# Rework of the RWKV-7 scan preparation: scaled receptance moved to GpSimd through per-row exponential buffers, bonus projection moved into the first chunk

A Trainium2 kernel in raw Bass, reviewed for correctness before it was run.

## The reference

~~~python
import math
import jax, jax.numpy as jnp
from jax import lax
import numpy as np
D_MODEL = 1024
BATCH = 1
SEQ = 512
DEPTH = 1
CHUNK = 64
Q_BLOCK = 128
MLA_HEADS = 8
MLA_NOPE = 64
MLA_ROPE = 32
MLA_V = 64
MLA_Q_RANK = 384
MLA_KV_RANK = 256
ROPE_THETA = 10000.0
RWKV_HEADS = 8
RWKV_HEAD = 64
RWKV_WIDTH = RWKV_HEADS * RWKV_HEAD
DECAY_RANK = 64
AAA_RANK = 64
GATE_RANK = 128
GN_EPS = 64e-5
N_GROUPS = 4
EXPERTS_PER_GROUP = 8
N_EXPERTS = N_GROUPS * EXPERTS_PER_GROUP
TOP_K_IN_GROUP = 2
EXPERT_FF = 256
RMS_EPS = 1e-6
N_BRANCHES = 2
NEG_INF = -1e30
MLA_IN = MLA_Q_RANK + MLA_KV_RANK + MLA_ROPE
RWKV_IN = 3 * RWKV_WIDTH + DECAY_RANK + AAA_RANK + GATE_RANK
GATE_IN = N_BRANCHES * D_MODEL
IN_WIDTH = MLA_IN + RWKV_IN + GATE_IN
IN_SPLITS = (MLA_Q_RANK, MLA_Q_RANK + MLA_KV_RANK, MLA_IN, MLA_IN + RWKV_IN)
RWKV_SPLITS = (RWKV_WIDTH, 2 * RWKV_WIDTH, 3 * RWKV_WIDTH, 3 * RWKV_WIDTH + DECAY_RANK, 3 * RWKV_WIDTH + DECAY_RANK + AAA_RANK)
kernel_name = 'hybrid_mla_rwkv7_hmoe_block'
def _rmsnorm(x, g):
    xf = x.astype(jnp.float32)
    y = xf * lax.rsqrt(jnp.mean(xf * xf, axis=-1, keepdims=True) + RMS_EPS)
    return (y * g.astype(jnp.float32)).astype(x.dtype)
def _modulate(x, g, shift, scale):
    return _rmsnorm(x, g) * (1.0 + scale) + shift
def _rope_tables(positions):
    inv_freq = jnp.power(ROPE_THETA, -jnp.arange(0, MLA_ROPE, 2, dtype=jnp.float32) / MLA_ROPE)
    ang = positions.astype(jnp.float32)[..., None] * inv_freq
    return jnp.cos(ang), jnp.sin(ang)
def _apply_rope(x, cos, sin):
    xf = x.astype(jnp.float32)
    x1, x2 = jnp.split(xf, 2, axis=-1)
    return jnp.concatenate([x1 * cos - x2 * sin, x2 * cos + x1 * sin], axis=-1).astype(x.dtype)
def _mla_branch(cq, ckv, kr, cos, sin, g_cq, w_uq, g_ckv, w_ukv):
    b, s, _ = cq.shape
    q = (_rmsnorm(cq, g_cq) @ w_uq).reshape(b, s, MLA_HEADS, MLA_NOPE + MLA_ROPE)
    kv = (_rmsnorm(ckv, g_ckv) @ w_ukv).reshape(b, s, MLA_HEADS, MLA_NOPE + MLA_V)
    q_nope, q_rope = q[..., :MLA_NOPE], q[..., MLA_NOPE:]
    k_nope, v = kv[..., :MLA_NOPE], kv[..., MLA_NOPE:]
    q_rope = _apply_rope(q_rope, cos[:, :, None, :], sin[:, :, None, :])
    k_rope = _apply_rope(kr, cos, sin)
    scale = 1.0 / math.sqrt(MLA_NOPE + MLA_ROPE)
    outs = []
    for qb in range(s // Q_BLOCK):
        q0, k_end = qb * Q_BLOCK, (qb + 1) * Q_BLOCK
        scores = (jnp.einsum('bqhd,bkhd->bhqk', q_nope[:, q0:k_end], k_nope[:, :k_end])
                  + jnp.einsum('bqhr,bkr->bhqk', q_rope[:, q0:k_end], k_rope[:, :k_end]))
        scores = scores.astype(jnp.float32) * scale
        q_chunk = (q0 + jnp.arange(Q_BLOCK)) // CHUNK
        k_chunk = jnp.arange(k_end) // CHUNK
        mask = k_chunk[None, :] <= q_chunk[:, None]
        scores = jnp.where(mask, scores, NEG_INF)
        p = jax.nn.softmax(scores, axis=-1).astype(v.dtype)
        outs.append(jnp.einsum('bhqk,bkhd->bqhd', p, v[:, :k_end]))
    return jnp.concatenate(outs, axis=1).reshape(b, s, MLA_HEADS * MLA_V)
def _token_shift(z, mu):
    z_prev = jnp.pad(z, ((0, 0), (1, 0), (0, 0)))[:, :-1]
    return z + (z_prev - z) * mu
def _rwkv7_step(state, inp):
    r, w, k, v, kk, a = inp
    sa = jnp.einsum('bhvk,bhk->bhv', state, -kk)
    state = state * w[:, :, None, :] + sa[..., None] * (kk * a)[:, :, None, :] + v[..., None] * k[:, :, None, :]
    y = jnp.einsum('bhvk,bhk->bhv', state, r)
    return state, y
def _rwkv7_branch(zr, mu_shift, w_decay_up, decay_bias, w_a_up, a_bias, w_g_up, k_k, k_a, r_k, lnx_w, lnx_b):
    b, s, _ = zr.shape
    zs = _token_shift(zr, mu_shift).astype(jnp.float32)
    r, k, v, wd, ad, gd = jnp.split(zs, RWKV_SPLITS, axis=-1)
    w_log = -jax.nn.softplus(-(decay_bias + jnp.tanh(wd) @ w_decay_up)) - 0.5
    decay = jnp.exp(-jnp.exp(w_log))
    a = jax.nn.sigmoid(a_bias + ad @ w_a_up)
    g = jax.nn.sigmoid(gd) @ w_g_up
    def heads(t):
        return t.reshape(b, s, RWKV_HEADS, RWKV_HEAD)
    kk = heads(k * k_k)
    kk = kk / jnp.maximum(jnp.sqrt(jnp.sum(kk * kk, axis=-1, keepdims=True)), 1e-12)
    k = k * (1.0 + (a - 1.0) * k_a)
    r_h, k_h, v_h, w_h, a_h = heads(r), heads(k), heads(v), heads(decay), heads(a)
    xs = (jnp.swapaxes(r_h, 0, 1), jnp.swapaxes(w_h, 0, 1), jnp.swapaxes(k_h, 0, 1),
          jnp.swapaxes(v_h, 0, 1), jnp.swapaxes(kk, 0, 1), jnp.swapaxes(a_h, 0, 1))
    state0 = jnp.zeros((b, RWKV_HEADS, RWKV_HEAD, RWKV_HEAD), jnp.float32)
    _, y = lax.scan(_rwkv7_step, state0, xs)
    y = jnp.swapaxes(y, 0, 1)
    mean = jnp.mean(y, axis=-1, keepdims=True)
    var = jnp.mean(jnp.square(y - mean), axis=-1, keepdims=True)
    y = ((y - mean) * lax.rsqrt(var + GN_EPS)).reshape(b, s, RWKV_WIDTH) * lnx_w + lnx_b
    bonus = jnp.sum(r_h * k_h * r_k, axis=-1, keepdims=True) * v_h
    out = (y + bonus.reshape(b, s, RWKV_WIDTH)) * g
    return out.astype(zr.dtype)
def _hier_moe(h, w_rg, b_rg, w_re, b_re, w_gate, w_up, w_down):
    b, s, d = h.shape
    hf = h.reshape(b * s, d)
    g_logits = (hf @ w_rg).astype(jnp.float32) + b_rg.astype(jnp.float32)
    g_sel = jnp.argmax(g_logits, axis=-1)
    p_sel = jnp.max(jax.nn.softmax(g_logits, axis=-1), axis=-1, keepdims=True)
    e_logits = ((hf @ w_re).astype(jnp.float32) + b_re.astype(jnp.float32)).reshape(-1, N_GROUPS, EXPERTS_PER_GROUP)
    e_in_group = jnp.einsum('tge,tg->te', e_logits, jax.nn.one_hot(g_sel, N_GROUPS, dtype=jnp.float32))
    top_vals, top_idx = lax.top_k(e_in_group, TOP_K_IN_GROUP)
    weights = p_sel * jax.nn.softmax(top_vals, axis=-1)
    expert_id = g_sel[:, None] * EXPERTS_PER_GROUP + top_idx
    combine = jnp.einsum('tke,tk->te', jax.nn.one_hot(expert_id, N_EXPERTS, dtype=jnp.float32), weights).astype(h.dtype)
    y = jnp.zeros_like(hf)
    for e in range(N_EXPERTS):
        act = jax.nn.silu(hf @ w_gate[e]) * (hf @ w_up[e])
        y = y + combine[:, e:e + 1] * (act @ w_down[e])
    return y.reshape(b, s, d)
def _hybrid_layer(x, c, cos, sin, w_ada, b_ada, g_pre_mix, g_post_mix, g_pre_ffn, g_post_ffn,
                  w_in, g_cq, w_uq, g_ckv, w_ukv, w_o_mla, mu_shift, w_decay_up, decay_bias,
                  w_a_up, a_bias, w_g_up, k_k, k_a, r_k, lnx_w, lnx_b, w_o_rwkv, w_out,
                  w_router_group, b_router_group, w_router_expert, b_router_expert,
                  w_exp_gate, w_exp_up, w_exp_down):
    mod = jax.nn.silu(c) @ w_ada + b_ada
    shift1, scale1, gate1, shift2, scale2, gate2 = jnp.split(mod[:, None, :], 6, axis=-1)
    h = _modulate(x, g_pre_mix, shift1, scale1)
    z = h @ w_in
    cq, ckv, kr, zr, gate_logits = jnp.split(z, IN_SPLITS, axis=-1)
    o_mla = _mla_branch(cq, ckv, kr, cos, sin, g_cq, w_uq, g_ckv, w_ukv) @ w_o_mla
    o_rwkv = _rwkv7_branch(zr, mu_shift, w_decay_up, decay_bias, w_a_up, a_bias, w_g_up,
                           k_k, k_a, r_k, lnx_w, lnx_b) @ w_o_rwkv
    gate_a, gate_b = jnp.split(jax.nn.sigmoid(gate_logits), 2, axis=-1)
    y = (gate_a * o_mla + gate_b * o_rwkv) @ w_out
    x = x + gate1 * _rmsnorm(y, g_post_mix)
    h = _modulate(x, g_pre_ffn, shift2, scale2)
    y = _hier_moe(h, w_router_group, b_router_group, w_router_expert, b_router_expert,
                  w_exp_gate, w_exp_up, w_exp_down)
    return x + gate2 * _rmsnorm(y, g_post_ffn)
def setup_inputs(seed: int = 0) -> dict:
    key = jax.random.key(seed)
    ks = iter(jax.random.split(key, 40))
    L, D = DEPTH, D_MODEL
    def nrm(shape, scale):
        return jax.random.normal(next(ks), shape, jnp.float32) * scale
    def gain(shape):
        return 1.0 + nrm(shape, 0.02)
    x = nrm((BATCH, SEQ, D), 1.0)
    c = nrm((BATCH, D), 1.0)
    offsets = jax.random.randint(next(ks), (BATCH, 1), 0, 256, dtype=jnp.int32) * CHUNK
    positions = (offsets + jnp.arange(SEQ, dtype=jnp.int32)[None, :]).astype(jnp.int32)
    return {
        'x': x, 'c': c, 'positions': positions,
        'w_ada': nrm((L, D, 6 * D), 0.5 * D ** -0.5),
        'b_ada': nrm((L, 6 * D), 0.02),
        'g_pre_mix': gain((L, D)), 'g_post_mix': gain((L, D)),
        'g_pre_ffn': gain((L, D)), 'g_post_ffn': gain((L, D)),
        'w_in': nrm((L, D, IN_WIDTH), D ** -0.5),
        'g_cq': gain((L, MLA_Q_RANK)),
        'w_uq': nrm((L, MLA_Q_RANK, MLA_HEADS * (MLA_NOPE + MLA_ROPE)), MLA_Q_RANK ** -0.5),
        'g_ckv': gain((L, MLA_KV_RANK)),
        'w_ukv': nrm((L, MLA_KV_RANK, MLA_HEADS * (MLA_NOPE + MLA_V)), MLA_KV_RANK ** -0.5),
        'w_o_mla': nrm((L, MLA_HEADS * MLA_V, D), (MLA_HEADS * MLA_V) ** -0.5),
        'mu_shift': jax.random.uniform(next(ks), (L, RWKV_IN), jnp.float32),
        'w_decay_up': nrm((L, DECAY_RANK, RWKV_WIDTH), 0.1 * DECAY_RANK ** -0.5),
        'decay_bias': jax.random.uniform(next(ks), (L, RWKV_WIDTH), jnp.float32, -5.0, -1.0),
        'w_a_up': nrm((L, AAA_RANK, RWKV_WIDTH), AAA_RANK ** -0.5),
        'a_bias': nrm((L, RWKV_WIDTH), 0.1),
        'w_g_up': nrm((L, GATE_RANK, RWKV_WIDTH), GATE_RANK ** -0.5),
        'k_k': 0.85 + nrm((L, RWKV_WIDTH), 0.02),
        'k_a': gain((L, RWKV_WIDTH)),
        'r_k': nrm((L, RWKV_HEADS, RWKV_HEAD), 0.1),
        'lnx_w': gain((L, RWKV_WIDTH)),
        'lnx_b': nrm((L, RWKV_WIDTH), 0.02),
        'w_o_rwkv': nrm((L, RWKV_WIDTH, D), RWKV_WIDTH ** -0.5),
        'w_out': nrm((L, D, D), D ** -0.5),
        'w_router_group': nrm((L, D, N_GROUPS), D ** -0.5),
        'b_router_group': nrm((L, N_GROUPS), 0.01),
        'w_router_expert': nrm((L, D, N_EXPERTS), D ** -0.5),
        'b_router_expert': nrm((L, N_EXPERTS), 0.01),
        'w_exp_gate': nrm((L, N_EXPERTS, D, EXPERT_FF), D ** -0.5),
        'w_exp_up': nrm((L, N_EXPERTS, D, EXPERT_FF), D ** -0.5),
        'w_exp_down': nrm((L, N_EXPERTS, EXPERT_FF, D), EXPERT_FF ** -0.5),
    }
def reference(x, c, positions, w_ada, b_ada, g_pre_mix, g_post_mix, g_pre_ffn, g_post_ffn,
              w_in, g_cq, w_uq, g_ckv, w_ukv, w_o_mla, mu_shift, w_decay_up, decay_bias,
              w_a_up, a_bias, w_g_up, k_k, k_a, r_k, lnx_w, lnx_b, w_o_rwkv, w_out,
              w_router_group, b_router_group, w_router_expert, b_router_expert,
              w_exp_gate, w_exp_up, w_exp_down):
    cos, sin = _rope_tables(positions)
    for l in range(DEPTH):
        x = _hybrid_layer(x, c, cos, sin, w_ada[l], b_ada[l], g_pre_mix[l], g_post_mix[l],
                          g_pre_ffn[l], g_post_ffn[l], w_in[l], g_cq[l], w_uq[l], g_ckv[l],
                          w_ukv[l], w_o_mla[l], mu_shift[l], w_decay_up[l], decay_bias[l],
                          w_a_up[l], a_bias[l], w_g_up[l], k_k[l], k_a[l], r_k[l], lnx_w[l],
                          lnx_b[l], w_o_rwkv[l], w_out[l], w_router_group[l], b_router_group[l],
                          w_router_expert[l], b_router_expert[l], w_exp_gate[l], w_exp_up[l],
                          w_exp_down[l])
    return x
_drawn_inputs = setup_inputs
def setup_inputs(seed=0):
    import zlib
    import numpy as np
    out = dict(_drawn_inputs(seed))
    spreads = {}
    factors = {'g_post_ffn': 26.521,
     'g_cq': 4.486,
     'g_ckv': 2.856,
     'lnx_w': 2.749,
     'b_router_expert': 6.1,
     'w_decay_up': 8.0,
     'lnx_b': 8.0}
    for name, (base, spread) in spreads.items():
        noise = np.random.default_rng([zlib.crc32(name.encode()), seed]).standard_normal(out[name].shape)
        drawn = base * np.exp(spread * noise) if base else spread * noise
        out[name] = __import__('jax').numpy.asarray(drawn.astype(out[name].dtype))
    for name, factor in factors.items():
        out[name] = (out[name] * factor).astype(out[name].dtype)
    return out
~~~

## The kernel before

This version passed the check below.

Parts that the change does not touch are left out, as marked.

~~~python
import math
from contextlib import ExitStack
import numpy as np
import concourse.bass as bass
from concourse import mybir
F32 = mybir.dt.float32
I32 = mybir.dt.int32
U32 = mybir.dt.uint32
ALU = mybir.AluOpType
ACT = mybir.ActivationFunctionType
AX = mybir.AxisListType
P = 128
S = 512
D = 1024
NT = S // P
ND = D // P
HEADS = 8
NOPE, ROPE, VD = 64, 32, 64
QR, KVR = 384, 256
RW = 512
NJ = RW // P
ZR = 3 * RW + 64 + 64 + 128
NZ = ZR // P
C_CKV, C_KR, C_ZR = QR, QR + KVR, QR + KVR + ROPE
C_GATE = C_ZR + ZR
NE, NG, EG, FF = 32, 4, 8, 256
ATT_SCALE = 1.0 / math.sqrt(NOPE + ROPE)
RMS_EPS, GN_EPS = 1e-6, 64e-5
DECAY = -math.exp(-0.5)
CH = 128
NC = S // CH
LEVELS = 7
LAG = 3
CAP = 64
XPAIR = (2 * S - 1) // CAP // 2 + 1
XBLK = 2 * XPAIR
NP1 = NE // 2
NPAIR = NP1 + XPAIR
FAR = 1 << 20
NEG = -1e30
ROPE_THETA = 10000.0
ROUND = 1.5 * 2.0 ** 23
TWO_PI = 2 * math.pi
ROWS = {}
_at = 0
for _n, _k in (("b_ada", 48), ("g_pre_mix", 8), ("g_pre_ffn", 8), ("c", 8), ("g_cq", 3), ("g_ckv", 2),
               ("mu_shift", 14), ("decay_bias", 4), ("a_bias", 4), ("k_k", 4), ("k_a", 4), ("r_k", 4),
               ("lnx_w", 4), ("lnx_b", 4), ("inv_freq", 1)):
    ROWS[_n] = (_at, _k)
    _at += _k
NROWS = _at
# ... lines 52 to 58 left out
def job_list():
    jobs = ["par", "ada0", "ada1", "ada2", "ada3"]
    jobs += [f"xT{j}" for j in range(ND)]
    jobs += ["cq0", "cq1", "cq2", "ckv0", "cqss", "ckv1", "kr", "ckvss", "krs"]
    jobs += [f"z{j}" for j in range(0, 4)] + ["ada4"]
    jobs += [f"z{j}" for j in range(4, 8)] + ["ada5"]
    jobs += [f"z{j}" for j in range(8, 12)] + ["ada6"]
    jobs += ["z12", "z13"]
    for t in range(2):
        jobs += [f"qr{t}", f"qs{t}"]
    jobs += [f"qn{j}" for j in range(4)] + [f"kn{j}" for j in range(4)] + [f"v{i}" for i in range(NT)]
    jobs += ["ada7"]
    units = [(h, q) for h in range(HEADS) for q in range(NT)]
    for u in range(len(units) + LAG):
        if u < len(units):
            jobs.append("s%d_%d" % units[u])
        if u >= LAG:
            h, q = units[u - LAG]
            jobs.append(f"t{h}_{q}")
            if q == NT - 1:
                jobs.append(f"o{h}")
    for name in ("uw", "ua", "kss", "ug", "bon"):
        jobs += [f"{name}{j}" for j in range(NJ)]
    for c in range(NC):
        for g in range(2):
            jobs += [f"mr{c}_{g}_{b}" for b in range(2)]
            jobs += [f"nr{c}_{g}_{b}" for b in range(2)]
        jobs += [f"tok{c}_{n}" for n in range(3)]
        jobs += [f"x{c}_{g}" for g in range(2)]
        for l in range(1, LEVELS):
            jobs += [f"p{c}_{l}_{g}" for g in range(2)]
            if l < LEVELS - 1:
                jobs += [f"dx{c}_{l}_{g}" for g in range(2)]
            jobs += [f"dt{c}_{l}_{g}" for g in range(2)]
        jobs += [f"rhs{c}_{g}" for g in range(2)] + [f"sa{c}"] + [f"y{c}_{g}" for g in range(2)]
        if c < NC - 1:
            jobs += [f"st{c}"]
    jobs += [f"gm{j}" for j in range(NJ)] + [f"gv{j}" for j in range(NJ)]
    for hf in range(2):
        for k in ("ga", "gb", "om", "or"):
            jobs += [f"{k}{hf}_{j}" for j in range(4)]
            if k == "gb":
                jobs.append(f"ada{8 + hf}")
    for i in range(NT):
        jobs += [f"yo{i}_{n}" for n in range(2)]
        if i == 1:
            jobs += ["ada10", "ada11"]
    jobs += [f"hT{j}" for j in range(ND)] + ["lgT", "lg", "rank"]
    return jobs
def layer(nc, I, out):
    JOBS = {n: i for i, n in enumerate(job_list())}
    TP1, TP2, TP3 = two_pi_parts()
    with ExitStack() as ctx:
        arena = ctx.enter_context(nc.sbuf_tensor("arena", [P, 206 * 256], F32))
        XD = nc.dram_tensor("normed_tokens", [S, D], F32).ap()
        YD = nc.dram_tensor("expert_rows", [2 * S, D], F32).ap()
        TABD = nc.dram_tensor("block_table", [P * NPAIR, 4], I32).ap()
        ps = ctx.enter_context(nc.psum_tensor("ps", [P, 8, 512], F32))
# ... lines 117 to 126 left out
        def sem(name):
            if name not in sems:
                sems[name] = ctx.enter_context(nc.semaphore(name))
# ... lines 130 to 132 left out
        SLOT, NSLOT = 16, 3
        HT = at(48, ND, S)
        X = at(64, NT, D)
        SQ = at(64, 5, S)
        Q, K, V = at(64, HEADS, S), at(80, HEADS, S), at(96, NT, RW)
        CQ, CKV, KR, KRS = at(104, 3, S), at(110, 2, S), at(114, S), at(116, S)
        OT = at(118, NJ, S)
        ZS = at(126, NZ, S)
        RAW = at(154, 4, S + 1)
        PROWS = at(104, P)
        IDXP, IDXF, IDXX = (at(k, P).bitcast(I32) for k in (104.5, 105, 105.5))
        POSI = at(106, S).bitcast(I32)
        ACC = at(163, 2, S)
        ACC2 = at(110, 2, S)
        TR = at(167, 5, S)
        SWK = at(180, 8, 32)
        COS, SIN = at(181, S), at(183, S)
        NPR = 4
        PR, PT = at(161, NPR, S), at(169, 2, NT, S)
        AR = at(64, NJ, NC, 2, CH)
        CUM = KT = at(80, NJ, S)
        RESET = BT = at(88, NJ, S)
        G, SW, AA = at(96, NJ, S), at(104, NJ, S), at(154, NJ, S)
        T1, KK = at(163, NJ, S), at(171, NJ, S)
        RZ, KZ, VZ = ZS[:, 0:4], ZS[:, 4:8], ZS[:, 8:12]
        XI, XT, SA = at(104, HEADS, CH), at(108, HEADS, CH), at(112, HEADS, VD)
        BTOK, KTOK, VTOK, ST = at(114, RW), at(116, RW), at(150, RW), at(152, NJ, VD)
        TOK = [BTOK, KTOK, VTOK]
        MOFF = at(154, 2, HEADS, CH)
        MR, NR = at(163, HEADS, 2 * CH), at(171, HEADS, 2 * CH)
        P1, RHS = at(179, HEADS, CH), at(183, HEADS, VD)
        BONUS, YT = RZ, KZ
        GA, GB, MIX = at(163, 4, S), at(171, 4, S), at(80, ND, S)
        XN2, YS, JUNK = at(128, NT, D), at(128, NT, D), at(104, D)
        TUP = at(108, S)
        MODW = at(144, ND, S)
        NB = 4
        XG, HG, YB = at(48, 2, D), at(144, 2, ND, P), at(156, 2, D)
        SIL, ACTB, ACTT = at(152, 2, FF), at(154, 2, FF), at(56, 2, 2, P)
        WG = [at(k, ND, 2, FF) for k in (0, 24, 80, 104)]
        WD = [at(k + 16, 2, D) for k in (0, 24, 80, 104)]
        HALF = (slice(0, CAP), slice(CAP, 2 * CAP))
        X_BANKS, GU_BANK, DN_BANK, AT_BANK = (0, 1), (2, 3), (4, 5), 6
        YL = at(0, NT, 2, D)
        IDENT, XU, MASKS, MASK2 = at(185, P), at(185.5, P), at(186, LEVELS, P), at(189.5, 2, P)
        BO, BOM, ONES, PAR = at(190.5, P), at(191, P), at(191.5, P), at(192, P)
        GROW = at(192.5, 2, D)
        COLS = at(200.5, 160)
        MODA1, MODB1, MODA2, MODB2 = (COLS[:, 8 * i:8 * i + 8] for i in range(4))
        OMKA, SS2, RS2, SIGN = COLS[:, 32:36], COLS[:, 36:40], COLS[:, 40:44], COLS[:, 44:45]
        SSY, SS4 = COLS[:, 48:56], COLS[:, 56:60]
        SILC, SS, RSTD = COLS[:, 64:72], COLS[:, 72:76], COLS[:, 76:80]
        RSUM, RINV = COLS[:, 96:128], COLS[:, 128:160]
        WR = at(201.25, ND, 36)
        MX, NMX = at(202.5, 32), at(202.75, 32)
        MID, FDEC = at(203, NJ, NC), at(203.25, NJ, NC)
        COMB = at(203.5, NT, NE)
        BR = at(204, 36)
        LOGITS = at(163, NT, 36)
        GHOT, GEXP = at(164, NT, NG), at(164.25, NT, NG)
        EIN, ETMP, HOTS = at(164.5, NT, EG), at(164.75, NT, EG), at(165, 2, NT, EG)
        HOT1, HOT2 = HOTS[:, 0], HOTS[:, 1]
        GMX, PSEL, EMX1, EMX2, TMX = (at(165.5 + 0.0625 * k, NT) for k in range(5))
        W12 = at(165.875, 2, NT)
        W1, E21 = W12[:, 0], W12[:, 1]
        RANKW = at(166, 8)
        LT = at(176, S)
        SEL = at(170, 3, NT, NE)
        RANK, CNT = at(171.5, NT, NE), at(172, NE)
        EXTRA, INCL, EIDX, UNIT = at(172.25, NE), at(172.5, NE), at(172.75, NE), at(173, NE)
        STMP = at(168, 2, NT, NE)
        RK, EK, XK, QK, HK = (at(173.5 + 0.03125 * k, 2, NT) for k in range(5))
        OVT, OVS, BIDX = at(174, XBLK, NE), at(182, XBLK), at(182.25, XBLK)
        OVE, OVN, OVA = at(182.5, XBLK).bitcast(I32), at(182.9375, 1).bitcast(I32), at(182.75, XBLK).bitcast(I32)
        TOK4, EIDI, BIDI = at(183, 2, NT).bitcast(I32), at(183.25, NE).bitcast(I32), at(183.5, XBLK).bitcast(I32)
        REC = at(184, 2, NT, 4).bitcast(I32)
        ROWI = at(184.25, 2, NT).bitcast(I32)
        GI, SR = at(184.375, 2, 4).bitcast(I32), at(184.5, 2, 4).bitcast(I32)
        TAB = at(166.25, NPAIR, 4).bitcast(I32)
        DEFT = at(179, NPAIR, 4).bitcast(I32)
        def par(v, j=None):
            a, k = ROWS[v]
            return PAR[:, a:a + k] if j is None else PAR[:, a + j:a + j + 1]
        def wsrc(w, c0, n, k=ND):
            return w[:, c0:c0 + n].rearrange("(k p) n -> p k n", p=P)
        W = {n: I[n][0] for n in ("w_ada", "w_in", "w_uq", "w_ukv", "w_o_mla", "w_o_rwkv", "w_out")}
# ... lines 219 to 235 left out
        SEQ = {n: i for i, (n, _, _) in enumerate(items)}
        NPARTS = {"uq": 12, "ukv": 4, "ups": 3, "oo0": 2, "oo1": 2}
# ... lines 238 to 259 left out
        LAST_JOB = {"cq": "cq2", "kv": "krs", "r": "z3", "k": "z7", "vv": "z11", "wag": "z13", "uq": "qn3",
                    "ukv": "v3", "ups": "ug3", "ga0": "ga0_3", "ga1": "ga1_3", "gb0": "gb0_3", "gb1": "gb1_3",
                    "oo0": "or0_3", "oo1": "or1_3", "wo0": "yo3_0", "wo1": "yo3_1"}
        UNITS = [(h, q) for h in range(HEADS) for q in range(NT)]
        BASE = [sum(1 for n in JOBS.values() if n % 8 == b) for b in range(8)]
# ... lines 265 to 271 left out
        def _(sp):
# ... lines 273 to 378 left out
            sp.wait_ge(sem("out_stored"), 16 * NT)
        @block.gpsimd
        def _(pool):
            step = [0]
            def link(ins):
                step[0] += 1
                ins.then_inc(sem("pool_step"), 1)
                pool.wait_ge(sem("pool_step"), step[0])
            nc.gpsimd.iota(IDXP, [[0, P]], base=0, channel_multiplier=1).then_inc(sem("iota"), 1)
            pool.wait_ge(sem("iota"), 1)
            nc.gpsimd.iota(IDXF, [[1, P]], base=0, channel_multiplier=0).then_inc(sem("iota"), 1)
            pool.wait_ge(sem("iota"), 2)
            nc.gpsimd.memset(ONES, 1.0).then_inc(sem("ones"), 1)
            pool.wait_ge(sem("ones"), 1)
            link(nc.gpsimd.memset(RAW[:, :, 0:1], 0.0))
            wait_weights(pool, "kv")
            kv = wbuf("kv", ND, 288)
            link(nc.gpsimd.tensor_copy(SWK[:, :, 0:16], kv[:, :, 272:288]))
            nc.gpsimd.tensor_copy(SWK[:, :, 16:32], kv[:, :, 256:272]).then_inc(sem("swk"), 1)
            pool.wait_ge(sem("swk"), 1)
            full(pool, "z0")
            link(nc.gpsimd.memset(Q[96:100], 1.0))
            link(nc.gpsimd.affine_select(out=Q[96:100], in_=Q[96:100], compare_op=ALU.is_ge, fill=0.0, base=0,
                                        pattern=[[0, HEADS], [1, S]], channel_multiplier=-P))
            link(nc.gpsimd.affine_select(out=Q[96:100], in_=Q[96:100], compare_op=ALU.is_ge, fill=0.0, base=63,
                                        pattern=[[0, HEADS], [-1, S]], channel_multiplier=P))
            link(nc.gpsimd.memset(K[96:100], NEG))
            link(nc.gpsimd.affine_select(out=K[96:100], in_=K[96:100], compare_op=ALU.is_ge, fill=0.0, base=-64,
                                        pattern=[[0, HEADS], [1, S]], channel_multiplier=-P))
            nc.gpsimd.affine_select(out=K[96:100], in_=K[96:100], compare_op=ALU.is_ge, fill=0.0, base=127, pattern=[[0, HEADS], [-1, S]], channel_multiplier=P).then_inc(sem("chunk_mask"), 1)
            pool.wait_ge(sem("chunk_mask"), 1)
            pool.wait_ge(sem("k_rope0"), 1)
            nc.gpsimd.tensor_copy(K[64:96, 1:HEADS, :], K[64:96, 0:1, :].to_broadcast([32, HEADS - 1, S])).then_inc(sem("k_rope"), 1)
            pool.wait_ge(sem("k_rope"), 1)
            for j in range(NJ):
                pool.wait_ge(sem("kk0"), j + 1)
            pool.wait_ge(sem("decay"), 1)
            for j in range(NJ):
                drained(pool, f"ua{j}")
                link(nc.gpsimd.tensor_scalar(RESET[:, j, :], AA[:, j, :], par("k_a", j), OMKA[:, j:j + 1], ALU.mult, ALU.add))
                nc.gpsimd.tensor_tensor(KZ[:, j, :], KZ[:, j, :], RESET[:, j, :], ALU.mult).then_inc(sem("k_scaled"), 1)
                pool.wait_ge(sem("k_scaled"), j + 1)
            for c in range(NC):
                if c > 0:
                    full(pool, f"sa{c - 1}")
                for g in range(2):
                    drained(pool, f"mr{c}_{g}_0")
                    drained(pool, f"mr{c}_{g}_1")
                    mt = MR[:, 4 * g:4 * g + 4, 0:CH]
                    xt = XT[:, 4 * g:4 * g + 4, :]
                    link(nc.gpsimd.tensor_tensor(xt, mt, MASKS[:, 0:1, :].to_broadcast([P, 4, CH]), ALU.mult))
                    nc.gpsimd.tensor_tensor(xt, xt, IDENT.unsqueeze(1).to_broadcast([P, 4, CH]), ALU.add).then_inc(sem("xt_start"), 1)
                    pool.wait_ge(sem("xt_start"), 2 * c + g + 1)
                for l in range(1, LEVELS):
                    for g in range(2):
                        if l > 2:
                            full(pool, f"p{c}_{l - 2}_{g}")
                        nc.gpsimd.tensor_tensor(MOFF[:, l % 2, 4 * g:4 * g + 4, :], MR[:, 4 * g:4 * g + 4, 0:CH], MASKS[:, l:l + 1, :].to_broadcast([P, 4, CH]), ALU.mult).then_inc(sem("moff"), 1)
                        pool.wait_ge(sem("moff"), 2 * ((LEVELS - 1) * c + l - 1) + g + 1)
            full(pool, "hT0")
            nc.gpsimd.iota(TOK4, [[0, 2], [P, NT]], base=0, channel_multiplier=1).then_inc(sem("route_iota"), 1)
            nc.gpsimd.iota(EIDI, [[1, NE]], base=0, channel_multiplier=0).then_inc(sem("route_iota"), 1)
            nc.gpsimd.iota(BIDI, [[1, XBLK]], base=0, channel_multiplier=0).then_inc(sem("route_iota"), 1)
            nc.gpsimd.iota(DEFT, [[4, NPAIR], [1, 4]], base=FAR, channel_multiplier=4 * NPAIR).then_inc(sem("table_default"), 1)
            full(pool, "lgT")
            link(nc.gpsimd.memset(XG, 0.0))
            pool.wait_ge(sem("records"), 1)
            pool.wait_ge(sem("table_cleared"), 16)
            for k in range(2):
                for i in range(NT):
                    nc.gpsimd.indirect_dma_start(TABD, bass.IndirectOffsetOnAxis(ap=ROWI[:, k, i:i + 1].bitcast(U32), axis=0),
                                                 REC[:, k, i, :], None).then_inc(sem("table_filled"), 16)
            pool.wait_ge(sem("table_landed"), 16)
            pool.wait_ge(sem("xn_stored"), 16 * NT)
            def gather(m, s, landed_sem):
                link_to(nc.gpsimd.tensor_copy(GI[:, s, :], TAB[:, m, :]), "gi", m)
                nc.gpsimd.indirect_dma_start(XG[:, s, :], None, XD, bass.IndirectOffsetOnAxis(ap=GI[:, s, 0:1].bitcast(U32), axis=0),
                                             bounds_check=S - 1, oob_is_err=False).then_inc(sem(landed_sem), 16)
            def record(m, s):
                link_to(nc.gpsimd.tensor_copy(SR[:, s, :], TAB[:, m, :]), "sr_ready", m)
            def link_to(ins, name, m):
                ins.then_inc(sem(name), 1)
# ... lines 461 to 480 left out
            with pool.If(more > 0):
                for i in range(XPAIR):
                    m = NP1 + i
                    active = pool.value_load(OVA[0:1, i:i + 1], min_val=0, max_val=1)
                    with pool.If(active > 0):
# ... lines 486 to 489 left out
                        pool.wait_ge(sem("more_stored"), 16 * i + 16)
            nc.gpsimd.tensor_copy(GI[:, 0, 3:4], GI[:, 0, 2:3]).then_inc(sem("rows_stored"), 1)
        @block.tensor
        def _(pe):
            T = nc.tensor
            state = {"n": 0}
            def fill(job):
# ... lines 497 to 501 left out
                return ps[:, n % 8, :]
            def project(job, lhs, rhs, n_k, o=None):
                b = fill(job)
                o = b if o is None else o(b)
# ... lines 506 to 525 left out
            mm = T.transpose(b[:, 0:NROWS], PROWS[0:NROWS, :], IDENT[0:NROWS, 0:NROWS])
            mm.then_inc(psum_full[bank_of("par")], 1)
            pe.wait_ge(sem("ones"), 1)
            for c in range(4):
# ... lines 530 to 589 left out
            for u in range(len(UNITS) + LAG):
                if u < len(UNITS):
                    hd, q = UNITS[u]
                    project(f"s{hd}_{q}", lambda k: Q[0:100, hd, q * P:(q + 1) * P],
                            lambda k: K[0:100, hd, 0:(q + 1) * P], 1, lambda b: b[:, 0:(q + 1) * P])
                if u >= LAG:
# ... lines 596 to 609 left out
            wait_weights(pe, "ups")
            up = wbuf("ups", 2, 512)
            pe.wait_ge(sem("lowrank"), 2)
            for j in range(NJ):
                project(f"uw{j}", lambda k: up[0:64, 0, j * P:(j + 1) * P], lambda k: ZS[0:64, 12, :], 1)
            for j in range(NJ):
                project(f"ua{j}", lambda k: up[64:128, 0, j * P:(j + 1) * P], lambda k: ZS[64:128, 12, :], 1)
            for j in range(NJ):
                pe.wait_ge(sem("kk_sq"), j + 1)
                project(f"kss{j}", lambda k: BO, lambda k: T1[:, j, :], 1)
            for j in range(NJ):
                project(f"ug{j}", lambda k: up[:, 1, j * P:(j + 1) * P], lambda k: ZS[:, 13, :], 1)
            for j in range(NJ):
                pe.wait_ge(sem("rk"), j + 1)
                project(f"bon{j}", lambda k: BO, lambda k: RZ[:, j, :], 1)
            pe.wait_ge(sem("rwkv_in"), 1)
            for c in range(NC):
                cs = slice(c * CH, (c + 1) * CH)
                for g in range(2):
                    r = slice(64 * g, 64 * g + 64)
                    for name, src in (("mr", BT), ("nr", KT)):
                        for n in range(2):
                            b = fill(f"{name}{c}_{g}_{n}")
                            for m in range(2):
                                j = 2 * n + m
                                mm = T.matmul(b[:, m * 256:(m + 1) * 256], src[r, j, cs],
                                              AR[r, j, c, :, :].rearrange("p a t -> p (a t)"), start=True, stop=True)
                            mm.then_inc(psum_full[bank_of(f"{name}{c}_{g}_{n}")], 1)
                for n, src in enumerate((BT, KT, VZ)):
                    b = fill(f"tok{c}_{n}")
                    for j in range(NJ):
                        mm = T.transpose(b[:, j * P:(j + 1) * P], src[:, j, cs], IDENT)
                    mm.then_inc(psum_full[bank_of(f"tok{c}_{n}")], 1)
                for g in range(2):
                    b = fill(f"x{c}_{g}")
                    pe.wait_ge(sem("xt_start"), 2 * c + g + 1)
                    for j in range(4):
                        mm = T.transpose(b[:, j * P:(j + 1) * P], XT[:, 4 * g + j, :], IDENT)
                    mm.then_inc(psum_full[bank_of(f"x{c}_{g}")], 1)
                def stage(job, g, lhs, rhs):
                    b = fill(job)
                    for j in range(4):
                        mm = T.matmul(b[:, j * P:(j + 1) * P], lhs[:, 4 * g + j, :], rhs[:, 4 * g + j, :], start=True, stop=True)
                    mm.then_inc(psum_full[bank_of(job)], 1)
                for l in range(1, LEVELS):
                    for g in range(2):
                        pe.wait_ge(sem("moff"), 2 * ((LEVELS - 1) * c + l - 1) + g + 1)
                        drained(pe, f"x{c}_{g}" if l == 1 else f"dx{c}_{l - 1}_{g}")
                        stage(f"p{c}_{l}_{g}", g, MOFF[:, l % 2], XI)
                    if l < LEVELS - 1:
                        for g in range(2):
                            drained(pe, f"p{c}_{l}_{g}")
# ... lines 662 to 671 left out
                for g in range(2):
                    r = slice(64 * g, 64 * g + 64)
                    b = fill(f"rhs{c}_{g}")
                    if c > 0:
                        drained(pe, f"st{c - 1}")
                        for j in range(4):
                            T.matmul(b[:, j * 64:j * 64 + 64], AR[r, j, c, 0, :], ST[r, j, :], start=(j == 0),
                                     stop=False, skip_group_check=True)
                    for j in range(4):
                        hd = 2 * j + g
                        mm = T.matmul(b[:, j * 64:j * 64 + 64], NR[:, 4 * g + j, 0:CH], VTOK[:, hd * 64:hd * 64 + 64],
                                      start=(c == 0), stop=True, skip_group_check=c > 0)
                    mm.then_inc(psum_full[bank_of(f"rhs{c}_{g}")], 1)
# ... lines 685 to 848 left out
        def _(act):
# ... lines 850 to 854 left out
            A = nc.scalar.activation
            drained(act, "par")
            A(SILC, par("c"), ACT.Silu).then_inc(sem("silc"), 1)
            act.wait_ge(sem("silc"), 1)
            for i in range(NT):
# ... lines 860 to 868 left out
            for i in range(NT):
                nc.scalar.activation(X[:, i, :], X[:, i, :], ACT.Copy, scale=RSTD[:, i:i + 1]).then_inc(sem("xn"), 1)
                act.wait_ge(sem("xn"), i + 1)
            drained(act, "ada3")
            for j in range(1, ND, 2):
                full(act, f"xT{j}")
                A(HT[:, j, :], bank(f"xT{j}"), ACT.Identity, bias=MODB1[:, j:j + 1], scale=MODA1[:, j:j + 1]).then_inc(psum_free[bank_of(f"xT{j}")], 1)
                drained(act, f"xT{j}")
            for k, t in enumerate((SIN, COS)):
# ... lines 878 to 915 left out
            for u in range(len(UNITS) + LAG):
                if u < len(UNITS):
# ... lines 918 to 921 left out
                    if u >= NPR:
                        full(act, "t%d_%d" % UNITS[u - NPR])
                    A(PR[:, u % NPR, 0:n], bank(job)[:, 0:n], ACT.Exp, bias=NMX[:, u:u + 1], scale=ATT_SCALE,
                      accum_out=RSUM[:, u:u + 1]).then_inc(psum_free[bank_of(job)], 1)
                    drained(act, job)
# ... lines 927 to 934 left out
            def gate(name, dst, vec):
                for j in range(NJ):
                    job = f"{name}{j}"
                    full(act, job)
                    A(dst[:, j, :], bank(job), ACT.Sigmoid, bias=par(vec, j)).then_inc(psum_free[bank_of(job)], 1)
                    drained(act, job)
            gate("uw", SW, "decay_bias")
            for j in range(NJ):
                act.wait_ge(sem("kk0"), j + 1)
                A(T1[:, j, :], KK[:, j, :], ACT.Square).then_inc(sem("kk_sq"), 1)
                act.wait_ge(sem("kk_sq"), j + 1)
            gate("ua", AA, "a_bias")
            for j in range(NJ):
                full(act, f"kss{j}")
                A(T1[:, j, :], bank(f"kss{j}"), ACT.Sqrt).then_inc(psum_free[bank_of(f"kss{j}")], 1)
                drained(act, f"kss{j}")
            for j in range(NJ):
                full(act, f"ug{j}")
                nc.scalar.copy(G[:, j, :], bank(f"ug{j}")).then_inc(psum_free[bank_of(f"ug{j}")], 1)
                drained(act, f"ug{j}")
            act.wait_ge(sem("decay"), 1)
            A(FDEC, FDEC, ACT.Exp, scale=DECAY).then_inc(sem("e_f"), 1)
            act.wait_ge(sem("e_f"), 1)
            act.wait_ge(sem("decay"), 2)
            A(SW, SW, ACT.Exp, scale=DECAY).then_inc(sem("e_a"), 1)
            act.wait_ge(sem("e_a"), 1)
            act.wait_ge(sem("kkn"), 1)
            A(T1, CUM, ACT.Exp, scale=DECAY).then_inc(sem("e_r"), 1)
            act.wait_ge(sem("e_r"), 1)
            act.wait_ge(sem("r_done"), 1)
            A(T1, CUM, ACT.Exp, scale=-DECAY).then_inc(sem("e_b"), 1)
            act.wait_ge(sem("e_b"), 1)
            for c in range(NC):
                for n in range(3):
                    full(act, f"tok{c}_{n}")
                    nc.scalar.copy(TOK[n], bank(f"tok{c}_{n}")).then_inc(psum_free[bank_of(f"tok{c}_{n}")], 1)
                    drained(act, f"tok{c}_{n}")
                for g in range(2):
                    full(act, f"x{c}_{g}")
                    nc.scalar.copy(XI[:, 4 * g:4 * g + 4].rearrange("p a b -> p (a b)"), bank(f"x{c}_{g}")).then_inc(psum_free[bank_of(f"x{c}_{g}")], 1)
                    drained(act, f"x{c}_{g}")
                for l in range(1, LEVELS):
# ... lines 977 to 986 left out
                for g in range(2):
                    job = f"y{c}_{g}"
                    full(act, job)
                    r = slice(64 * g, 64 * g + 64)
                    nc.scalar.copy(YT[r, :, c * CH:(c + 1) * CH], bank(job)[r].rearrange("p (j t) -> p j t", t=CH)).then_inc(psum_free[bank_of(job)], 1)
                    drained(act, job)
            for j in range(NJ):
                act.wait_ge(sem("y_c"), j + 1)
                A(T1[:, j, :], YT[:, j, :], ACT.Square).then_inc(sem("y_sq"), 1)
                act.wait_ge(sem("y_sq"), j + 1)
            for j in range(NJ):
# ... lines 998 to 1029 left out
            for j in range(1, ND, 2):
                full(act, f"hT{j}")
                A(HT[:, j, :], bank(f"hT{j}"), ACT.Identity, bias=MODB2[:, j:j + 1], scale=MODA2[:, j:j + 1]).then_inc(psum_free[bank_of(f"hT{j}")], 1)
                drained(act, f"hT{j}")
            act.wait_ge(sem("gmax"), 1)
            A(GEXP, GEXP, ACT.Exp).then_inc(sem("gexp"), 1)
            act.wait_ge(sem("gexp"), 1)
            act.wait_ge(sem("emax"), 1)
            A(E21, E21, ACT.Exp).then_inc(sem("eexp"), 1)
            act.wait_ge(sem("eexp"), 1)
            def silu(m, p):
# ... lines 1041 to 1049 left out
            def take_y(m, p):
                act.wait_ge(sem("dn_full"), m * 2 + 2)
                act.wait_ge(sem("sr_ready"), m + 1)
                A(YB[:, p, 512:], ps[:, DN_BANK[1], :], ACT.Copy, scale=SR[:, p, 2:3].bitcast(F32)).then_inc(sem("dn_free1"), 1)
            def pair(m, p):
                silu(m, p)
# ... lines 1056 to 1084 left out
        def _(dve):
# ... lines 1086 to 1108 left out
            full(dve, "par")
            v.tensor_copy(PAR[:, 0:NROWS], bank("par")[:, 0:NROWS]).then_inc(psum_free[bank_of("par")], 1)
            drained(dve, "par")
            link(v.tensor_scalar(OMKA, par("k_a"), -1.0, 1.0, ALU.mult, ALU.add))
# ... lines 1113 to 1212 left out
            def shift(j):
                drained(dve, f"z{j}")
                raw = RAW[:, j % 4, :]
                link(v.tensor_tensor(ZS[:, j, :], raw[:, 0:S], raw[:, 1:], ALU.subtract))
                v.scalar_tensor_tensor(ZS[:, j, :], ZS[:, j, :], par("mu_shift", j), raw[:, 1:], ALU.mult, ALU.add).then_inc(sem("zs"), 1)
                dve.wait_ge(sem("zs"), j + 1)
            for n in range(3):
# ... lines 1220 to 1259 left out
            for j in range(NJ):
                if j == 0:
                    drained(dve, f"t{HEADS - 1}_{NT - 1}")
                v.tensor_scalar(KK[:, j, :], KZ[:, j, :], par("k_k", j), None, ALU.mult).then_inc(sem("kk0"), 1)
                dve.wait_ge(sem("kk0"), j + 1)
            full(dve, "uw0")
            link(v.memset(RESET, 1.0))
            link(v.memset(RESET.rearrange("p j (c t) -> p (j c) t", t=CH)[:, :, 0:1], 0.0))
            for j in range(NJ):
                drained(dve, f"uw{j}")
            link(v.tensor_tensor_scan(CUM.rearrange("p j s -> p (j s)"), RESET.rearrange("p j s -> p (j s)"),
                                     SW.rearrange("p j s -> p (j s)"), 0.0, ALU.mult, ALU.add))
            cum = CUM.rearrange("p j (c t) -> p (j c) t", t=CH)
            mid = MID.rearrange("p j c -> p (j c)")
            link(v.tensor_copy(mid.unsqueeze(2), cum[:, :, CH // 2:CH // 2 + 1]))
            link(v.tensor_tensor(cum, cum, mid.unsqueeze(2).to_broadcast([P, NJ * NC, CH]), ALU.subtract))
            link(v.tensor_copy(FDEC.rearrange("p j c -> p (j c)").unsqueeze(2), cum[:, :, CH - 1:CH]))
            v.tensor_tensor(FDEC[:, :, 0:NC - 1], FDEC[:, :, 0:NC - 1], MID[:, :, 1:NC], ALU.add).then_inc(sem("decay"), 1)
            dve.wait_ge(sem("decay"), 1)
            v.tensor_tensor(SW, CUM, SW, ALU.subtract).then_inc(sem("decay"), 1)
            dve.wait_ge(sem("decay"), 2)
            for j in range(NJ):
                drained(dve, f"kss{j}")
                link(v.tensor_scalar(T1[:, j, :], T1[:, j, :], 1e-12, None, ALU.max))
                link(v.reciprocal(T1[:, j, :], T1[:, j, :]))
                ins = v.tensor_tensor(KK[:, j, :], KK[:, j, :], T1[:, j, :], ALU.mult)
                if j < NJ - 1:
                    link(ins)
                else:
                    ins.then_inc(sem("kkn"), 1)
                    dve.wait_ge(sem("kkn"), 1)
            a4 = AR.rearrange("p j c a t -> p (j c) a t")
            fold = lambda x: x.rearrange("p j (c t) -> p (j c) t", t=CH)
            dve.wait_ge(sem("e_a"), 1)
            link(v.scalar_tensor_tensor(a4[:, :, 0, :], fold(KK), -1.0, fold(SW), ALU.mult, ALU.mult))
            for j in range(NJ):
                drained(dve, f"ua{j}")
            link(v.tensor_tensor(KK, KK, AA, ALU.mult))
            dve.wait_ge(sem("e_r"), 1)
            v.tensor_tensor(a4[:, :, 1, :], fold(RZ), fold(T1), ALU.mult).then_inc(sem("r_done"), 1)
            dve.wait_ge(sem("r_done"), 1)
            for j in range(NJ):
                dve.wait_ge(sem("k_scaled"), j + 1)
                v.scalar_tensor_tensor(RZ[:, j, :], RZ[:, j, :], par("r_k", j), KZ[:, j, :], ALU.mult, ALU.mult).then_inc(sem("rk"), 1)
                dve.wait_ge(sem("rk"), j + 1)
            dve.wait_ge(sem("e_b"), 1)
            link(v.tensor_tensor(BT, KK, T1, ALU.mult))
            dve.wait_ge(sem("e_f"), 1)
            for j in range(NJ):
                drained(dve, f"ug{j}")
            v.tensor_tensor(KT, KZ, T1, ALU.mult).then_inc(sem("rwkv_in"), 1)
            dve.wait_ge(sem("rwkv_in"), 1)
            for j in range(NJ):
                full(dve, f"bon{j}")
                v.tensor_tensor(BONUS[:, j, :], bank(f"bon{j}"), VZ[:, j, :], ALU.mult).then_inc(psum_free[bank_of(f"bon{j}")], 1)
                drained(dve, f"bon{j}")
            for c in range(NC):
                for g in range(2):
                    for name, dst in (("mr", MR), ("nr", NR)):
                        for n in range(2):
                            job = f"{name}{c}_{g}_{n}"
                            full(dve, job)
                            q = 4 * g + 2 * n
                            v.tensor_tensor(dst[:, q:q + 2, :], bank(job).rearrange("p (h t) -> p h t", h=2), MASK2.rearrange("p a t -> p (a t)").unsqueeze(1).to_broadcast([P, 2, 2 * CH]), ALU.mult).then_inc(psum_free[bank_of(job)], 1)
                            drained(dve, job)
                for l in range(1, LEVELS):
                    for name, dst in (("dx", XI), ("dt", XT)):
                        if name == "dx" and l == LEVELS - 1:
                            continue
                        for g in range(2):
                            job = f"{name}{c}_{l}_{g}"
                            full(dve, job)
                            d = dst[:, 4 * g:4 * g + 4, :].rearrange("p a b -> p (a b)")
                            v.tensor_tensor(d, bank(job), d, ALU.add).then_inc(psum_free[bank_of(job)], 1)
                            drained(dve, job)
                full(dve, f"sa{c}")
                v.tensor_copy(SA.rearrange("p a b -> p (a b)"), bank(f"sa{c}")).then_inc(psum_free[bank_of(f"sa{c}")], 1)
                drained(dve, f"sa{c}")
# ... lines 1338 to 1547 left out
_INS = ['x', 'c', 'positions', 'w_ada', 'b_ada', 'g_pre_mix', 'g_post_mix', 'g_pre_ffn', 'g_post_ffn',
# ... lines 1549 to 1552 left out
def kernel(**inputs):
# ... lines 1554 to 1559 left out
    for name in _INS:
        a = _np.ascontiguousarray(inputs[name])
        arrays[f"in_{name}"] = a
        aps[name] = nc.dram_tensor(f"in_{name}", a.shape, _mybir.dt.from_np(a.dtype), kind="ExternalInput").ap()
    freq = _np.tile((ROPE_THETA ** (-_np.arange(0, ROPE, 2) / ROPE)).astype(_np.float32), 128 // (ROPE // 2))[None, :]
    arrays["rope_inv_freq"] = freq
    aps["inv_freq"] = nc.dram_tensor("rope_inv_freq", freq.shape, _mybir.dt.float32, kind="ExternalInput").ap()
    out = nc.dram_tensor("out_0", (1, S, D), _mybir.dt.float32, kind="ExternalOutput").ap()
# ... lines 1568 to 1571 left out
~~~

## The change

The change shortens the serial VectorE stretch before the chunked RWKV scan. ScalarE writes exp(DECAY·CUM) into four separate buffers `ER[j]` as soon as the cumulative decay is ready, and GpSimd multiplies them by `RZ` into the second half of `AR`. ScalarE therefore no longer has to hold `T1` for two exponentials in turn. The r·k·r_k bonus (VectorE product, `bon` matmuls and their drain) moves behind the first chunk's masking work, so TensorE can start the scan earlier. An unused `COMB` view is dropped.

~~~diff
--- before.py
+++ after.py
@@ -76,16 +76,18 @@
             h, q = units[u - LAG]
             jobs.append(f"t{h}_{q}")
             if q == NT - 1:
                 jobs.append(f"o{h}")
-    for name in ("uw", "ua", "kss", "ug", "bon"):
+    for name in ("uw", "ua", "kss", "ug"):
         jobs += [f"{name}{j}" for j in range(NJ)]
     for c in range(NC):
         for g in range(2):
             jobs += [f"mr{c}_{g}_{b}" for b in range(2)]
             jobs += [f"nr{c}_{g}_{b}" for b in range(2)]
         jobs += [f"tok{c}_{n}" for n in range(3)]
         jobs += [f"x{c}_{g}" for g in range(2)]
+        if c == 0:
+            jobs += [f"bon{j}" for j in range(NJ)]
         for l in range(1, LEVELS):
             jobs += [f"p{c}_{l}_{g}" for g in range(2)]
             if l < LEVELS - 1:
                 jobs += [f"dx{c}_{l}_{g}" for g in range(2)]
@@ -153,8 +155,9 @@
         CUM = KT = at(80, NJ, S)
         RESET = BT = at(88, NJ, S)
         G, SW, AA = at(96, NJ, S), at(104, NJ, S), at(154, NJ, S)
         T1, KK = at(163, NJ, S), at(171, NJ, S)
+        ER = [at(k, S) for k in (112, 114, 116, 179)]
         RZ, KZ, VZ = ZS[:, 0:4], ZS[:, 4:8], ZS[:, 8:12]
         XI, XT, SA = at(104, HEADS, CH), at(108, HEADS, CH), at(112, HEADS, VD)
         BTOK, KTOK, VTOK, ST = at(114, RW), at(116, RW), at(150, RW), at(152, NJ, VD)
         TOK = [BTOK, KTOK, VTOK]
@@ -185,9 +188,8 @@
         RSUM, RINV = COLS[:, 96:128], COLS[:, 128:160]
         WR = at(201.25, ND, 36)
         MX, NMX = at(202.5, 32), at(202.75, 32)
         MID, FDEC = at(203, NJ, NC), at(203.25, NJ, NC)
-        COMB = at(203.5, NT, NE)
         BR = at(204, 36)
         LOGITS = at(163, NT, 36)
         GHOT, GEXP = at(164, NT, NG), at(164.25, NT, NG)
         EIN, ETMP, HOTS = at(164.5, NT, EG), at(164.75, NT, EG), at(165, 2, NT, EG)
@@ -417,8 +419,13 @@
                 drained(pool, f"ua{j}")
                 link(nc.gpsimd.tensor_scalar(RESET[:, j, :], AA[:, j, :], par("k_a", j), OMKA[:, j:j + 1], ALU.mult, ALU.add))
                 nc.gpsimd.tensor_tensor(KZ[:, j, :], KZ[:, j, :], RESET[:, j, :], ALU.mult).then_inc(sem("k_scaled"), 1)
                 pool.wait_ge(sem("k_scaled"), j + 1)
+            for j in range(NJ):
+                pool.wait_ge(sem("e_r"), j + 1)
+                nc.gpsimd.tensor_tensor(AR[:, j, :, 1, :], RZ[:, j, :].rearrange("p (c t) -> p c t", t=CH),
+                                        ER[j].rearrange("p (c t) -> p c t", t=CH), ALU.mult).then_inc(sem("r_done"), 1)
+                pool.wait_ge(sem("r_done"), j + 1)
             for c in range(NC):
                 if c > 0:
                     full(pool, f"sa{c - 1}")
                 for g in range(2):
@@ -618,11 +625,8 @@
                 pe.wait_ge(sem("kk_sq"), j + 1)
                 project(f"kss{j}", lambda k: BO, lambda k: T1[:, j, :], 1)
             for j in range(NJ):
                 project(f"ug{j}", lambda k: up[:, 1, j * P:(j + 1) * P], lambda k: ZS[:, 13, :], 1)
-            for j in range(NJ):
-                pe.wait_ge(sem("rk"), j + 1)
-                project(f"bon{j}", lambda k: BO, lambda k: RZ[:, j, :], 1)
             pe.wait_ge(sem("rwkv_in"), 1)
             for c in range(NC):
                 cs = slice(c * CH, (c + 1) * CH)
                 for g in range(2):
@@ -645,8 +649,12 @@
                     pe.wait_ge(sem("xt_start"), 2 * c + g + 1)
                     for j in range(4):
                         mm = T.transpose(b[:, j * P:(j + 1) * P], XT[:, 4 * g + j, :], IDENT)
                     mm.then_inc(psum_full[bank_of(f"x{c}_{g}")], 1)
+                if c == 0:
+                    for j in range(NJ):
+                        pe.wait_ge(sem("rk"), j + 1)
+                        project(f"bon{j}", lambda k: BO, lambda k: RZ[:, j, :], 1)
                 def stage(job, g, lhs, rhs):
                     b = fill(job)
                     for j in range(4):
                         mm = T.matmul(b[:, j * P:(j + 1) * P], lhs[:, 4 * g + j, :], rhs[:, 4 * g + j, :], start=True, stop=True)
@@ -957,12 +965,12 @@
             act.wait_ge(sem("e_f"), 1)
             act.wait_ge(sem("decay"), 2)
             A(SW, SW, ACT.Exp, scale=DECAY).then_inc(sem("e_a"), 1)
             act.wait_ge(sem("e_a"), 1)
+            for j in range(NJ):
+                A(ER[j], CUM[:, j, :], ACT.Exp, scale=DECAY).then_inc(sem("e_r"), 1)
+                act.wait_ge(sem("e_r"), j + 1)
             act.wait_ge(sem("kkn"), 1)
-            A(T1, CUM, ACT.Exp, scale=DECAY).then_inc(sem("e_r"), 1)
-            act.wait_ge(sem("e_r"), 1)
-            act.wait_ge(sem("r_done"), 1)
             A(T1, CUM, ACT.Exp, scale=-DECAY).then_inc(sem("e_b"), 1)
             act.wait_ge(sem("e_b"), 1)
             for c in range(NC):
                 for n in range(3):
@@ -1294,26 +1302,17 @@
             link(v.scalar_tensor_tensor(a4[:, :, 0, :], fold(KK), -1.0, fold(SW), ALU.mult, ALU.mult))
             for j in range(NJ):
                 drained(dve, f"ua{j}")
             link(v.tensor_tensor(KK, KK, AA, ALU.mult))
-            dve.wait_ge(sem("e_r"), 1)
-            v.tensor_tensor(a4[:, :, 1, :], fold(RZ), fold(T1), ALU.mult).then_inc(sem("r_done"), 1)
-            dve.wait_ge(sem("r_done"), 1)
-            for j in range(NJ):
-                dve.wait_ge(sem("k_scaled"), j + 1)
-                v.scalar_tensor_tensor(RZ[:, j, :], RZ[:, j, :], par("r_k", j), KZ[:, j, :], ALU.mult, ALU.mult).then_inc(sem("rk"), 1)
-                dve.wait_ge(sem("rk"), j + 1)
             dve.wait_ge(sem("e_b"), 1)
             link(v.tensor_tensor(BT, KK, T1, ALU.mult))
             dve.wait_ge(sem("e_f"), 1)
             for j in range(NJ):
                 drained(dve, f"ug{j}")
+            dve.wait_ge(sem("k_scaled"), NJ)
+            dve.wait_ge(sem("r_done"), NJ)
             v.tensor_tensor(KT, KZ, T1, ALU.mult).then_inc(sem("rwkv_in"), 1)
             dve.wait_ge(sem("rwkv_in"), 1)
-            for j in range(NJ):
-                full(dve, f"bon{j}")
-                v.tensor_tensor(BONUS[:, j, :], bank(f"bon{j}"), VZ[:, j, :], ALU.mult).then_inc(psum_free[bank_of(f"bon{j}")], 1)
-                drained(dve, f"bon{j}")
             for c in range(NC):
                 for g in range(2):
                     for name, dst in (("mr", MR), ("nr", NR)):
                         for n in range(2):
@@ -1321,8 +1320,16 @@
                             full(dve, job)
                             q = 4 * g + 2 * n
                             v.tensor_tensor(dst[:, q:q + 2, :], bank(job).rearrange("p (h t) -> p h t", h=2), MASK2.rearrange("p a t -> p (a t)").unsqueeze(1).to_broadcast([P, 2, 2 * CH]), ALU.mult).then_inc(psum_free[bank_of(job)], 1)
                             drained(dve, job)
+                if c == 0:
+                    for j in range(NJ):
+                        v.scalar_tensor_tensor(RZ[:, j, :], RZ[:, j, :], par("r_k", j), KZ[:, j, :], ALU.mult, ALU.mult).then_inc(sem("rk"), 1)
+                        dve.wait_ge(sem("rk"), j + 1)
+                    for j in range(NJ):
+                        full(dve, f"bon{j}")
+                        v.tensor_tensor(BONUS[:, j, :], bank(f"bon{j}"), VZ[:, j, :], ALU.mult).then_inc(psum_free[bank_of(f"bon{j}")], 1)
+                        drained(dve, f"bon{j}")
                 for l in range(1, LEVELS):
                     for name, dst in (("dx", XI), ("dt", XT)):
                         if name == "dx" and l == LEVELS - 1:
                             continue
~~~

## The check

The check is the build for the chip, then a run in the instruction-level simulator with its race detector on. The run must end, and the outputs must be finite and agree with the reference within bounds. The ways it can end:

A. it passes
B. a data race: two accesses to the same memory (SBUF, PSUM or DRAM) that nothing orders, a PSUM bank conflict among them
C. a semaphore race: a wait that different increments can meet, or an increment or clear that is not ordered with a wait and can change what the wait sees
D. deadlock or hang: instructions wait on each other for ever, whether the build finds the cycle, the simulator stops, or the run times out
E. NaN or inf turns up in an output or on the way
F. wrong values: finite, but they differ from the reference by more than the check allows
G. a read of memory that was never written or still holds another tile's data, or an access out of bounds
H. the build refuses the kernel: no space, an operand or instruction that the hardware rules do not allow, or a check of the builder such as low-precision accumulation
I. the chip stops the program with an error

## The review, before the run

**Scratch shared by GpSimd and VectorE (`RESET` = `BT`).** `RESET = BT = at(88, NJ, S)` is one 8 KiB region.

- GpSimd uses it as scratch while scaling k. For each j it writes `RESET[:, j, :]` from `AA`, then reads it in `tensor_tensor(KZ[:, j, :], KZ[:, j, :], RESET[:, j, :], ...)`, which increments `k_scaled`.
- VectorE later overwrites the whole region with `link(v.tensor_tensor(BT, KK, T1, ALU.mult))`.
- Before the change, the `rk` loop stood ahead of that write and waited `k_scaled` up to 4, so every GpSimd access was finished.
- Now the loop has moved into the chunk, and `dve.wait_ge(sem("k_scaled"), NJ)` stands after the `BT` write, just before `KT`.

Other orderings that could stand in for the lost one:
- VectorE waits `e_a`, the `ua` drains and `e_b` before `BT`.
- ScalarE's path to `e_b` goes through `e_f`, `decay`, `e_a`, its own `e_r` and `kkn`. None of these comes from GpSimd.
- ScalarE's old wait on `r_done` is removed, and the VectorE `r_done` wait also stands after `BT`.
- GpSimd's `decay` wait orders the earlier VectorE scan before GpSimd's writes. It does nothing in the reverse direction.

So no chain of semaphores leads from GpSimd's accesses to the `BT` write. By rough time, GpSimd's eight 512-column operations probably finish first: about 7 µs against 12 µs of VectorE work after `decay`. The values may therefore come out right, but nothing in the program orders the accesses. A detector that follows semaphores will report write/write and read/write on 88–96 KiB.

**`ER` buffers** (112, 114, 116, 179; 2 KiB each).
- They lie outside `SW` (104–112), `OT` (118–126) and `KK` (171–179).
- `ER[3]` lies in the old `PT[1]`. ScalarE has already waited `full(act, "uw0")`, which PE signals after the last attention matmul.
- Later owners are `SA`, `BTOK`, `KTOK` and `P1`. Their writers follow TensorE work behind `rwkv_in`, which VectorE raises only after `r_done` reaches 4. Safe.

**`AR`.** VectorE writes half 0 and GpSimd writes half 1, on disjoint bytes. PE reads after `rwkv_in`. Safe.

**`T1`, `CUM`.** `kkn` orders VectorE's last read of `T1` before the `e_b` write. The `ER` reads of `CUM` precede `e_b` on ScalarE, and VectorE writes `KT` after `e_b`. Safe.

**`RZ`, `KZ`.** The `rk` product overwrites `RZ` after `r_done` = 4 and reads `KZ` after `k_scaled` = 4. `YT` overwrites `KZ` only after `y0`, well behind this. Safe.

**Semaphore counts.** `e_r` has four increments against waits 1..4; `r_done` has four against 1..4 and NJ; `rk` has four against 1..4. Each has a single incrementing engine. Safe.

**PSUM banks and job order.** Taking `uw0` as u, the new positions are `mr`/`nr` u+16..23, `tok` u+24..26, `x` u+27..28, `bon` u+29..32, and `p0_1_0` u+33.
- PE fills in that same order.
- `bon0` needs `mr0_1_1` drained, and `bon3` needs `tok0_0` drained by ScalarE.
- `dt0_1_0` needs `bon0`, which VectorE drains before any `dx`.
- VectorE finishes all eight `mr`/`nr` drains before `rk`. There is no cycle, and the total job count, hence `BASE`, is unchanged.

**Numerics.** The formulas are the same, with the exponential computed per row. `COMB` has no visible use left; a hidden use would stop the build.

Least trust: the `BT` write, placed ahead of the `k_scaled` wait.

A 0.04, B 0.91, C 0.01, D 0.01, E 0.005, F 0.01, G 0.005, H 0.01, I 0

Forecast: B

## The result

The version failed with a data race.

~~~text
RaceCondition: Single-core race (core 0)
WRITE(arena) without proper synchronization with prior op READ(arena) which is Pool instruction #20, but this WRITE is only synchronized with Pool instructions through #18.
Prior Instruction I-381 :  PL TensorTensor wait:S[pool_step]>=8 out=[dt.float32@arena_set+34304:[[52736, 128], [1, 512]]] in=[dt.float32@arena_set+34304:[[52736, 128], [1, 512]], dt.float32@arena_set+22528:[[52736, 128], [1, 512]]] op=AluOpType.mult  update:S[k_scaled]++1
Current Instruction I-5999 : DVE TensorTensor wait:S[e_b]>=1 out=[dt.float32@arena_set+22528:[[52736, 128], [1, 2048]]] in=[dt.float32@arena_set+43776:[[52736, 128], [1, 2048]], dt.float32@arena_set+41728:[[52736, 128], [1, 2048]]] op=AluOpType.mult  update:S[dve_step]++1
~~~

## The repair

A later version passed the same check. Against the failing version:

~~~diff
--- before.py
+++ after.py
@@ -1298,23 +1298,23 @@
                     dve.wait_ge(sem("kkn"), 1)
             a4 = AR.rearrange("p j c a t -> p (j c) a t")
             fold = lambda x: x.rearrange("p j (c t) -> p (j c) t", t=CH)
             dve.wait_ge(sem("e_a"), 1)
             link(v.scalar_tensor_tensor(a4[:, :, 0, :], fold(KK), -1.0, fold(SW), ALU.mult, ALU.mult))
             for j in range(NJ):
                 drained(dve, f"ua{j}")
             link(v.tensor_tensor(KK, KK, AA, ALU.mult))
             dve.wait_ge(sem("e_b"), 1)
+            dve.wait_ge(sem("k_scaled"), NJ)
             link(v.tensor_tensor(BT, KK, T1, ALU.mult))
             dve.wait_ge(sem("e_f"), 1)
             for j in range(NJ):
                 drained(dve, f"ug{j}")
-            dve.wait_ge(sem("k_scaled"), NJ)
             dve.wait_ge(sem("r_done"), NJ)
             v.tensor_tensor(KT, KZ, T1, ALU.mult).then_inc(sem("rwkv_in"), 1)
             dve.wait_ge(sem("rwkv_in"), 1)
             for c in range(NC):
                 for g in range(2):
                     for name, dst in (("mr", MR), ("nr", NR)):
                         for n in range(2):
                             job = f"{name}{c}_{g}_{n}"
                             full(dve, job)
~~~

## Which parts matter

Each of these was run through the same check:

- only the part of the repair at lines 1307 to 1307 (from `link(v.tensor_tensor(BT, KK, T1, ALU.mult))`) of the failing version: passed the check
- only the part of the repair at lines 1311 to 1311 (from `dve.wait_ge(sem("k_scaled"), NJ)`) of the failing version: failed with a data race, as before

## Why

The fault is a wait that ended up on the wrong side of a write. `RESET = BT = at(88, NJ, S)` gives two names to one region. GpSimd uses it as scratch while scaling k, and VectorE later stores `BT` over all of it.

**The two instructions in the message.** Offsets count float32 elements, and `at(k, ...)` places a buffer at k × 256.
- The current instruction writes 2048 elements at 22528, which is 88 × 256. Its inputs start at 43776 (171, `KK`) and 41728 (163, `T1`). It is `link(v.tensor_tensor(BT, KK, T1, ALU.mult))`, and it covers all four rows of the region.
- The prior instruction increments `k_scaled` and has its output at 34304 (134, the start of `KZ`). It also reads 22528. It is `nc.gpsimd.tensor_tensor(KZ[:, j, :], KZ[:, j, :], RESET[:, j, :], ALU.mult)` in trip j = 0.
- Its `wait:S[pool_step]>=8` fits a count of `link` calls in the GpSimd block. One is on `RAW`, one on `SWK`, three on `Q` and two on `K`. The `tensor_scalar` of trip 0 is the eighth.

**What lost the ordering.** In the passing version the `rk` loop stood ahead of the `BT` write. Its four trips ran `dve.wait_ge(sem("k_scaled"), j + 1)`, so VectorE had seen `k_scaled` reach 4 before it touched the region.

The change moved the `rk` loop into chunk 0. It put one replacement, `dve.wait_ge(sem("k_scaled"), NJ)`, just ahead of the `KT` write. That protects `KZ`, which `KT` reads, but it stands after the `BT` write.

**What is left ahead of the `BT` write.** Once VectorE has raised `decay`, which GpSimd's scaling loop waits for, it waits on other engines for the `kss` drains, `e_a`, the `ua` drains and `e_b`.
- ScalarE makes all four.
- ScalarE reaches `e_b` through `e_f`, `decay`, `e_a`, its own `e_r` and `kkn`. GpSimd's scaling loop increments none of them.
- The old ScalarE wait on `r_done` is gone. The new VectorE wait on `r_done` also comes after `BT`.

The tool agrees: VectorE is ordered only after GpSimd instruction #18, and the unordered read is #20. Counting back in the code, #19 would be the `tensor_scalar` of trip 0 and #18 the `k_rope` copy before the loop. The rule behind the tool's numbers is not shown, so this mapping is an inference. The later trips have the same fault; the message names one pair.

**The repair.** Two lines change, and the part runs separate them.
- Inserting `dve.wait_ge(sem("k_scaled"), NJ)` before the `BT` write passed by itself.
- Removing the later copy by itself failed as before. With the insertion in place, VectorE has already passed the same wait at the later copy, so that deletion is only tidying.

The insertion is a cure. `k_scaled` is raised four times, once per trip, on completion of the product that reads `RESET`. Each product waits through `link` for the `tensor_scalar` that wrote its row. A value of `NJ` = 4 therefore means all eight scratch accesses have finished.

Nothing shown settles whether the two engines really overlap in time in the failing version, or what values it would have produced.

## On a chip

It could do harm on a chip: the Trainium skill's architecture page says the engines run in parallel, ordered only by semaphores, and calls unsynchronised access to the same memory a real hazard. If GpSimd lagged, `BT` could replace the scale factors before `KZ` was multiplied, or GpSimd could overwrite rows of `BT`, giving wrong values with nothing in the code to detect it. Whether the timing ever lets this happen was not run.

## The review in hindsight

The review forecast B and named the exact pair. The deciding step was to treat `RESET = BT = at(88, NJ, S)` as one region and ask what the moved `rk` loop had been ordering besides `KZ`. It then noted that the new wait "stands after the `BT` write, just before `KT`", and went through the remaining waits it listed, finding none that comes from GpSimd. The tool's two instructions are the ones it pointed at.

Two small points. It predicted reports of "write/write and read/write", while the tool printed one pair, a VectorE write against a GpSimd read. The estimate of "about 7 µs against 12 µs" is given without the cost per operation, and no run measured it; the review rightly did not rest the forecast on it. The buffers and counts it closed as safe raised no report when only the inserted wait was added.

## What to carry to other kernels

When a loop that contains a wait is moved, list every later access the wait was ordering at its old place, not only the operands of the loop itself. Look up all names of each region: here the wait looked as if it guarded `KZ`, but it also guarded the scratch `RESET`, which `BT` overwrites. Put the replacement wait before the first conflicting access; the same wait one write later left the race, and the added wait alone removed it.
